# A change to a kernel

A Trainium2 kernel in Tile for eight cores. Each change is traced through the code before it is run; then its result is given, and at the end why.

## The inputs

From the reference program:

~~~python
D_MODEL = 1024
BATCH = 1
SEQ = 1024
DEPTH = 1
CONV_WIDTH = D_MODEL // 2
CONV_K = 3
N_HEADS = 4
HEAD_DIM = D_MODEL // 16
V_DIM = 2 * HEAD_DIM
ATTN_WIDTH = N_HEADS * V_DIM
N_BRANCH = 2
D_FF = 4 * D_MODEL
Q_BLOCK = 128
EPS = 1e-6
IN_WIDTH = 3 * CONV_WIDTH + 3 * ATTN_WIDTH + N_BRANCH * D_MODEL
kernel_name = "hybrid_shortconv_diffattn_alibi_encoder"
_drawn_inputs = setup_float32
def setup_float32(seed: int = 0) -> dict:
    key = jax.random.key(0)
    ks = jax.random.split(key, 12)
    f32 = jnp.float32
    n = lambda k, shp: jax.random.normal(k, shp, dtype=f32)
    return {
        "x": n(ks[0], (BATCH, SEQ, D_MODEL)),
        "w_in": n(ks[1], (DEPTH, D_MODEL, IN_WIDTH)) * D_MODEL ** -0.5,
        "b_gate": 0.01 * n(ks[2], (DEPTH, N_BRANCH, D_MODEL)),
        "conv_w": n(ks[3], (DEPTH, CONV_K, CONV_WIDTH)) * CONV_K ** -0.5,
        "w_conv_out": n(ks[4], (DEPTH, CONV_WIDTH, D_MODEL)) * CONV_WIDTH ** -0.5,
        "lambda_qk": 0.1 * n(ks[5], (DEPTH, 4, HEAD_DIM)),
        "subln_g": 1.0 + 0.02 * n(ks[6], (DEPTH, V_DIM)),
        "w_attn_out": n(ks[7], (DEPTH, ATTN_WIDTH, D_MODEL)) * ATTN_WIDTH ** -0.5,
        "w_o": n(ks[8], (DEPTH, D_MODEL, D_MODEL)) * D_MODEL ** -0.5,
        "norm_g": 1.0 + 0.02 * n(ks[9], (DEPTH, 4, D_MODEL)),
        "w_ff1": n(ks[10], (DEPTH, D_MODEL, D_FF)) * D_MODEL ** -0.5,
        "w_ff2": n(ks[11], (DEPTH, D_FF, D_MODEL)) * D_FF ** -0.5,
    }
def setup_float32(seed=0):
    import zlib
    import numpy as np
    out = dict(_drawn_inputs(seed))
    spreads = {}
    factors = {'b_gate': 8.0, 'subln_g': 5.575}
    for name, (base, spread) in spreads.items():
        noise = np.random.default_rng([zlib.crc32(name.encode()), seed]).standard_normal(out[name].shape)
        drawn = base * np.exp(spread * noise) if base else spread * noise
        out[name] = __import__('jax').numpy.asarray(drawn.astype(out[name].dtype))
    for name, factor in factors.items():
        out[name] = (out[name] * factor).astype(out[name].dtype)
    return out
def setup_inputs():
    return {k: jnp.asarray(v).astype(jnp.bfloat16) for k, v in setup_float32(0).items()}
~~~

## The kernel

This version passes the check below.

~~~python
import numpy as np
import ml_dtypes
import concourse.bass as bass
from concourse import mybir
from concourse.replica_groups import (
    CoreAddress,
    get_dma_mask_from_physical,
    logical_to_physical_core_id,
)
BF = mybir.dt.bfloat16
F32 = mybir.dt.float32
AF = mybir.ActivationFunctionType
ALU = mybir.AluOpType
AX = mybir.AxisListType
DEPTH = 4
GROUPS = [list(range(8))]
NH = 4
EPS = 1e-6
def input_shard_spec():
    return {}
def _tables():
    bf = ml_dtypes.bfloat16
    ident = np.eye(128, dtype=np.float32).astype(bf)
    qaug = np.zeros((33, 1024), np.float32)
    kaug = np.zeros((NH, 33, 1024), np.float32)
    kaug[:, 32, :] = 1.0
    dd = np.zeros((NH, 128, 128), np.float32)
    a = np.arange(128, dtype=np.float32)
    for r in range(8):
        sl = slice(r * 128, (r + 1) * 128)
        qaug[3 * r, sl] = 1.0
        qaug[3 * r + 1, sl] = 1.0
        qaug[3 * r + 2, sl] = a
    for h in range(NH):
        s = 2.0 ** (-8.0 * (h + 1) / NH)
        dd[h] = -s * np.abs(a[:, None] - a[None, :])
        for r in range(8):
            for kb in range(8):
                if r == kb:
                    continue
                sg = 1.0 if r > kb else -1.0
                sl = slice(kb * 128, (kb + 1) * 128)
                kaug[h, 3 * r, sl] = sg * s * a
                kaug[h, 3 * r + 1, sl] = sg * s * 128.0 * (kb - r)
                kaug[h, 3 * r + 2, sl] = -sg * s
    return ident, qaug.astype(bf), kaug.astype(bf), dd.astype(bf)
def kernel(tc, ins, outs):
    nc = tc.nc
    x, out = ins["x"][0], outs[0][0]
    w_in, b_gate, conv_w = ins["w_in"][0], ins["b_gate"][0], ins["conv_w"][0]
    w_co, lqk, subg = ins["w_conv_out"][0], ins["lambda_qk"][0], ins["subln_g"]
    w_ao, w_o, ng = ins["w_attn_out"][0], ins["w_o"][0], ins["norm_g"][0]
    w1, w2 = ins["w_ff1"][0], ins["w_ff2"][0]
    ident_np, qaug_np, kaug_np, dd_np = _tables()
    ident_d = nc.inline_tensor(ident_np, name="identtab")
    qaug_d = nc.inline_tensor(qaug_np, name="qaugtab")
    kaug_d = nc.inline_tensor(kaug_np.reshape(NH * 33, 1024), name="kaugtab")
    q_ = np.arange(128)
    pair_d = nc.inline_tensor((q_[:, None] % 64 == q_[None, :] % 64).astype(np.float32), name="pairtab")
    dd_d = nc.inline_tensor(dd_np.reshape(NH * 128, 128), name="ddtab")
    V, S, G, T, Y = nc.vector, nc.scalar, nc.gpsimd, nc.tensor, nc.sync
    ET = mybir.EngineType
    from contextlib import ExitStack
    with ExitStack() as st:
        cst = st.enter_context(tc.sbuf_pool(name="cst", bufs=1))
        big = st.enter_context(tc.sbuf_pool(name="big", bufs=1))
        wts = st.enter_context(tc.sbuf_pool(name="wts", bufs=1))
        act = st.enter_context(tc.sbuf_pool(name="act", bufs=1))
        wk = st.enter_context(tc.sbuf_pool(name="wk", bufs=2))
        pmm = st.enter_context(tc.psum_pool(name="pmm", bufs=5))
        ptr = st.enter_context(tc.psum_pool(name="ptr", bufs=3))
        def mmt(name="mm"):
            return pmm.tile([128, 512], F32, name=name, tag="mm")
        def trt(name="tr"):
            return ptr.tile([128, 1024], BF, name=name, tag="tr")
        def act_t(name="ac"):
            return ptr.tile([128, 512], F32, name=name, tag="tr")
        zr = act.tile([128, 4, 128], BF, name="zr")
        gr = [act.tile([128, 8, 128], BF, name=f"gr{n}") for n in range(2)]
        orv = act.tile([128, 8, 128], BF, name="orv")
        uT = [big.tile([128, 4, 8, 128], BF, name=f"uT{h}", tag=f"b{2 + h}") for h in range(2)]
        ccm = tc.collective(
            replica_groups=GROUPS, shared_outs=[zr[:], gr[0][:], gr[1][:], orv[:], uT[1][:]], sems=5)
        cc = ccm.__enter__()
        st.enter_context(tc.manual_schedule(engines={ET.PE, ET.SP, ET.Activation, ET.DVE, ET.Pool}))
        xr = big.tile([128, 4, 1024], BF, name="xr", tag="b0")
        xown = big.tile([128, 1024], BF, name="xown", tag="b1")
        uown = act.tile([128, 8, 128], BF, name="uown", tag="t4")
        def load_x(i):
            if i < 4:
                Y.dma_start(out=xr[:, i, :], in_=x[i * 128:(i + 1) * 128, :])
            else:
                Y.dma_start(out=xown[:], in_=x[bass.ds((pid & 3) * 128 + 512, 128), :])
        load_x(0)
        pid = Y.partition_id()
        head = pid // 2
        win = wts.tile([128, 8, 704], BF, name="win", tag="win")
        w_in_v = w_in.rearrange("(t p) c -> p t c", p=128)
        bases = {0: 1536, 64: 2048, 256: 512, 320: 0, 384: 1024}
        def load_w(c0, dma=Y.dma_start):
            dma(out=win[:, :, c0:c0 + 64], in_=w_in_v[:, :, bass.ds(pid * 64 + bases[c0], 64)])
        def load_wg(n, dma=Y.dma_start):
            dma(out=win[:, :, 448 + n * 128:576 + n * 128],
                in_=w_in_v[:, :, bass.ds(pid * 128 + 3072 + n * 1024, 128)])
        g0 = cst.tile([128, 8], BF, name="g0")
        ident = cst.tile([128, 128], BF, name="ident")
        S.dma_start(out=ident[:], in_=ident_d[:, :])
        g0r = cst.tile([8, 128], BF, name="g0r")
        S.dma_start(out=g0r[:], in_=ng[0, :].rearrange("(t p) -> t p", p=128))
        load_x(4)
        load_x(1)
        load_w(0)
        load_w(64)
        load_x(2)
        load_x(3)
        Y.dma_start(out=win[:, :, 128:256], in_=w_in_v[:, :, bass.ds(head * 128 + 2560, 128)])
        kT = act.tile([128, 1024], BF, name="kT", tag="t2")
        qT = act.tile([128, 1024], BF, name="qT", tag="t1")
        Y.dma_start(out=qT[64:97, :], in_=qaug_d[:, :])
        Y.dma_start(out=kT[64:97, :], in_=kaug_d[bass.ds(head * 33, 33), :])
        ddt = cst.tile([128, 128], BF, name="ddt")
        Y.dma_start(out=ddt[:], in_=dd_d[bass.ds(head * 128, 128), :])
        bgb = cst.tile([128, 2], BF, name="bgb")
        cwb = cst.tile([128, 3], BF, name="cwb")
        lqb = cst.tile([128, 4, 64], BF, name="lqb")
        sgb = cst.tile([128, 1], BF, name="sgb")
        xo = act.tile([128, 1024], BF, name="xo")
        pairt = cst.tile([128, 128], F32, name="pairt")
        gb3 = cst.tile([128, 512], BF, name="gb3")
        gb = [cst.tile([128, 1024], BF, name=f"gb{gi}") for gi in (1, 2)]
        wco = wts.tile([128, 4, 1024], BF, name="wco")
        wao = wts.tile([128, 4, 1024], BF, name="wao")
        wo = wts.tile([128, 8, 1024], BF, name="wo", tag="wo")
        w1t = [wts.tile([128, 8, 512], BF, name=f"w1_{c}", tag=f"w1_{c}") for c in range(8)]
        wcov = w_co.rearrange("(r t q) c -> t r q c", t=4, q=16)
        waov = w_ao.rearrange("(t p) c -> p t c", p=128)
        wov = w_o.rearrange("(t p) c -> p t c", p=128)
        w1v = w1.rearrange("(t p) c -> p t c", p=128)
        w2v = w2.rearrange("(t p) c -> p t c", p=128)
        flight = []
        def paced(out, in_):
            d = Y.dma_start(out=out, in_=in_)
            if len(flight) >= DEPTH:
                tc.add_manual_dep(d.ins, flight[-DEPTH].ins.name,
                                  mybir.DependencyInfo(mybir.DependencyClass.Sync,
                                                       mybir.DependencyReason.DATA), reason="pace")
            flight.append(d)
        half = cst.tile([128, 1], F32, name="half")
        V.memset(half[:], -0.5)
        inner = act.tile([128, 514], BF, name="inner", tag="t9")
        hcs = act.tile([128, 512], BF, name="hcs")
        V.memset(hcs[:], 0.0)
        warm0 = mmt("warm0")
        for t in range(11):
            T.matmul(warm0[:], hcs[:, 0:128], hcs[:], start=True, stop=True)
        V.memset(inner[0:64, 0:1], 0.0)
        V.memset(inner[64:128, 513:514], 0.0)
        vt = act.tile([128, 8, 130], BF, name="vt", tag="t7")
        V.memset(vt[:, :, 128:130], 1.0)
        def rstd_of(ms_, n, name):
            r = wk.tile([128, n], F32, name=name, tag="rstr", bufs=4)
            t = wk.tile([128, n], F32, name=name + "t", tag="rst")
            G.tensor_scalar(t[:], ms_, EPS, None, ALU.add)
            G.tensor_tensor(r[:], t[:], half[:].broadcast_to([128, n]), ALU.pow)
            return r
        g0f = cst.tile([128, 8], F32, name="g0f")
        def fold(c0, n, ks=range(8)):
            for kt in ks:
                V.tensor_scalar(win[:, kt, c0:c0 + n], win[:, kt, c0:c0 + n], g0f[:, kt:kt + 1], None, ALU.mult)
        sqj = act.tile([128, 1024], BF, name="sqj")
        def x_tile(i):
            return xr[:, i, :] if i < 4 else xown[:]
        def x_stat(i):
            ssq = wk.tile([128, 1], F32, name="ssq", tag="ssq", bufs=4)
            S.activation(sqj[:], x_tile(i), AF.Square, scale=1.0 / 32, accum_out=ssq[:])
            return rstd_of(ssq[:], 1, "rx")
        def x_scale(i, r):
            V.tensor_scalar(x_tile(i), x_tile(i), r[:], None, ALU.mult)
        def x_tr(i):
            xt = x_tile(i)
            p = trt()
            for kt in range(8):
                T.transpose(p[:, kt * 128:(kt + 1) * 128], xt[:, kt * 128:(kt + 1) * 128], ident[:])
            return p
        def x_evac(i, p):
            dst = (uT[0][:, i] if i < 4 else uown[:]).rearrange("p k r -> p (k r)")
            if i in (2, 3):
                return S.activation(dst, p[:], AF.Copy)
            return V.tensor_copy(dst, p[:])
        def proj_mm(p, c0, hf, ts=slice(0, 4), ks=range(8)):
            for kt in ks:
                T.matmul(p[:, ts.start * 128:ts.stop * 128].rearrange("p (j r) -> p j r", r=128),
                         win[:, kt, c0:c0 + 128], uT[hf][:, ts, kt, :], start=(kt == 0), stop=(kt == 7))
        def qk_evac(p, hf):
            sl = slice(hf * 512, (hf + 1) * 512)
            S.activation(qT[0:64, sl], p[0:64, :], AF.Copy, scale=0.125)
            V.tensor_copy(kT[0:64, sl], p[64:128, :])
        def v_mm(p, i):
            hf, t = divmod(i, 4)
            for kt in range(8):
                m = T.matmul(p[:, t * 128:(t + 1) * 128], uT[hf][:, t, kt, :],
                             win[:, kt, 128:256], start=(kt == 0), stop=(kt == 7))
            return m
        def v_evac(p, hf):
            S.activation(vt[:, hf * 4:(hf + 1) * 4, 0:128], p[:].rearrange("p (t c) -> p t c", t=4), AF.Copy)
        def conv_mm(p, c0, ks=range(8)):
            for kt in ks:
                for hf in range(2):
                    T.matmul(p[hf * 64:(hf + 1) * 64, :].rearrange("p (j r) -> p j r", r=128),
                             win[:, kt, c0:c0 + 64], uT[hf][:, :, kt, :],
                             start=(kt == 0), stop=(kt == 7))
        gT = [act.tile([128, 8, 128], BF, name=f"gT{n}") for n in range(2)]
        bgs = cst.tile([128, 2], F32, name="bgs")
        def gate_evac(p, n, hf):
            S.activation(gT[n][:, hf * 4:(hf + 1) * 4, :].rearrange("p a b -> p (a b)"), p[:],
                         AF.Tanh, scale=0.5, bias=bgs[:, n:n + 1])
        def gate_mm(p, n, hf, ks=range(8)):
            return proj_mm(p, 448 + n * 128, hf, ks=ks)
        pq = [mmt(f"pq{hf}") for hf in range(2)]
        pv_ = [mmt(f"pv{hf}") for hf in range(2)]
        rs = {}
        def fold_pool(c0, n, ks=slice(0, 8)):
            m = ks.stop - ks.start
            G.tensor_tensor(win[:, ks, c0:c0 + n], win[:, ks, c0:c0 + n],
                            g0[:, ks].unsqueeze(2).broadcast_to([128, m, n]), ALU.mult)
        def member(arm, r):
            return logical_to_physical_core_id(arm.logical - arm.logical % 8 + r, arm.node_id_4)
        tr = {}
        for i in (0, 4, 1):
            rs[i] = x_stat(i)
        pg0 = trt("g0t")
        T.transpose(pg0[:, 0:8], g0r[:], ident[0:8, 0:8])
        V.tensor_copy(g0[:], pg0[:, 0:8])
        V.tensor_copy(g0f[:], g0[:])
        x_scale(0, rs[0])
        tr[0] = x_tr(0)
        x_evac(0, tr[0])
        x_scale(4, rs[4])
        tr[4] = x_tr(4)
        fold_pool(0, 64)
        x_scale(1, rs[1])
        sent = x_evac(4, tr[4])
        tr[1] = x_tr(1)
        for arm in tc.SwitchCoreId([ET.Pool], n=128):
            me = arm.logical % 8
            peers = [me // 4 * 4 + j for j in range(4)]
            total = 0
            for r in peers:
                peer = member(arm, r)
                to = CoreAddress.from_physical(peer)
                cc.remote_dma(uT[1][:, me % 4], uown[:], remote_sem=cc.sems[4], pid=to.pnc, routing_id=to.rid,
                              dma_engine_mask=get_dma_mask_from_physical(arm.pa.phys, peer))
                total += bin(get_dma_mask_from_physical(peer, arm.pa.phys)).count("1")
            cc.wait_inc(cc.sems[4], total, acquire=[uT[1][:]])
        fold(64, 64)
        x_evac(1, tr[1])
        for i in (2, 3):
            rs[i] = x_stat(i)
        fold_pool(128, 128, slice(4, 8))
        proj_mm(pq[0], 0, 0, slice(0, 1))
        x_scale(2, rs[2])
        tr[2] = x_tr(2)
        x_evac(2, tr[2])
        proj_mm(pq[0], 0, 0, slice(1, 2))
        x_scale(3, rs[3])
        tr[3] = x_tr(3)
        x_evac(3, tr[3])
        fold(128, 128, range(4))
        v_mm(pv_[0], 0)
        proj_mm(pq[0], 0, 0, slice(2, 3))
        v_mm(pv_[0], 1)
        proj_mm(pq[0], 0, 0, slice(3, 4))
        v_mm(pv_[0], 2)
        qk_evac(pq[0], 0)
        v_mm(pv_[0], 3)
        v_evac(pv_[0], 0)
        proj_mm(pq[1], 0, 1)
        qk_evac(pq[1], 1)
        for i in range(4, 8):
            v_mm(pv_[1], i)
        v_evac(pv_[1], 1)
        flight.extend([sent] * DEPTH)
        for c0 in (320, 384, 256):
            load_w(c0, paced)
        load_wg(0, paced)
        Y.dma_start(out=bgb[:], in_=b_gate[:, bass.ds(pid * 128, 128)].rearrange("n p -> p n"))
        for hf in range(2):
            Y.dma_start(out=cwb[hf * 64:(hf + 1) * 64, :],
                        in_=conv_w[:, bass.ds(pid * 64, 64)].rearrange("n p -> p n"))
        load_wg(1, paced)
        Y.dma_start(out=lqb[:].rearrange("p a b -> p (a b)"),
                    in_=lqk.flatten().unsqueeze(0).broadcast_to([128, 256]))
        Y.dma_start(out=sgb[:], in_=subg.rearrange("o p -> p o"))
        fold_pool(320, 128)
        fold_pool(256, 64)
        fold_pool(448, 128)
        fold_pool(576, 128)
        V.tensor_scalar(bgs[:], bgb[:], 0.5, None, ALU.mult)
        cws = cst.tile([128, 3], F32, name="cws")
        V.tensor_copy(cws[:], cwb[:])
        w2t = [None] * 8
        def load_w2(c):
            if c < 6:
                t = big.tile([128, 4, 1024], BF, name=f"w2_{c}", tag=f"b{c}")
            else:
                t = wts.tile([128, 4, 1024], BF, name=f"w2_{c}", tag=f"w1_{c - 6}")
            w2t[c] = t
            for k in range(4):
                paced(t[:, k, :], w2v[:, c * 4 + k, :])
        pT = [big.tile([128, 8, 512], BF, name=f"pT{hf}", tag=f"b{4 + hf}") for hf in range(2)]
        for gi in (1, 2):
            paced(gb[gi - 1][:], ng[gi, :].unsqueeze(0).broadcast_to([128, 1024]))
        Y.dma_start(out=pairt[:], in_=pair_d[:, :])
        for n in range(2):
            Y.dma_start(out=gb3[n * 64:(n + 1) * 64, :],
                        in_=ng[3, n * 512:(n + 1) * 512].unsqueeze(0).broadcast_to([64, 512]))
        paced(xo[:], x[bass.ds(pid * 128, 128), :])
        for t in range(4):
            paced(wco[:, t, :], wcov[t])
        for t in range(4):
            paced(wao[:, t, :], waov[:, t, :])
        for t in range(8):
            paced(wo[:, t, :], wov[:, t, :])
        for c in range(8):
            for k in range(4):
                paced(w1t[c][:, 2 * k:2 * k + 2, :], w1v[:, 2 * k:2 * k + 2, c * 512:(c + 1) * 512])
        load_w2(0)
        load_w2(1)
        mx = act.tile([128, 8, 2], F32, name="mx")
        mneg = act.tile([128, 8], BF, name="mneg")
        def s1(qb):
            for kh in range(2):
                p = mmt("s1")
                inb = (qb // 4 == kh)
                mm = T.matmul(p[:], qT[0:88, qb * 128:(qb + 1) * 128], kT[0:88, kh * 512:(kh + 1) * 512],
                              start=True, stop=not inb)
                if inb:
                    c = (qb % 4) * 128
                    mm = T.matmul(p[:, c:c + 128], ident[:], ddt[:], start=False, stop=True)
                V.reduce_max(mx[:, qb, kh:kh + 1], p[:], axis=AX.X)
            return mm
        def mrow(hf):
            sl = slice(hf * 4, hf * 4 + 4)
            V.tensor_reduce(mneg[:, sl], mx[:, sl, :], AX.X, ALU.max, negate=True)
            p = mmt("mr")
            for t in range(4):
                qb = hf * 4 + t
                T.matmul(p[:, t * 128:(t + 1) * 128], mneg[:, qb:qb + 1].broadcast_to([128, 128]),
                         ident[:], start=True, stop=True)
            S.activation(qT[96:97, hf * 512:hf * 512 + 256], p[96:97, 0:256], AF.Copy)
            V.tensor_copy(qT[96:97, hf * 512 + 256:(hf + 1) * 512], p[96:97, 256:512])
        def s2(hf, kbs):
            for kb in kbs:
                p = mmt("s2")
                inb = (kb // 4 == hf)
                mm = T.matmul(p[:], kT[0:97, kb * 128:(kb + 1) * 128], qT[0:97, hf * 512:(hf + 1) * 512],
                              start=True, stop=not inb)
                if inb:
                    c = (kb % 4) * 128
                    mm = T.matmul(p[:, c:c + 128], ident[:], ddt[:], start=False, stop=True)
                S.activation(pT[hf][:, kb, :], p[:], AF.Exp)
            return mm
        osend = act.tile([128, 8, 128], BF, name="osend")
        def pv(qb):
            hf, t = divmod(qb, 4)
            po = act_t("po")
            for kb in range(8):
                mm = T.matmul(po[:, 0:130], pT[hf][:, kb, t * 128:(t + 1) * 128], vt[:, kb, :],
                              start=(kb == 0), stop=(kb == 7))
            rl = wk.tile([128, 1], F32, name="rl", tag="rl")
            V.reciprocal(rl[:], po[:, 128:129])
            V.tensor_scalar(osend[:, qb, :], po[:, 0:128], rl[:], None, ALU.mult)
            return mm
        g12 = act.tile([128, 1024], BF, name="g12", tag="t6")
        xg2 = act.tile([128, 1024], BF, name="xg2")
        G.tensor_scalar(gb[0][:], gb[0][:], 0.5, None, ALU.mult)
        G.tensor_tensor(g12[:], gb[0][:], gb[1][:], ALU.mult)
        G.tensor_tensor(xg2[:], xo[:], gb[1][:], ALU.mult)
        s1(0)
        s1(1)
        ph = mmt("ph")
        conv_mm(ph, 320, range(0, 4))
        s1(2)
        conv_mm(ph, 320, range(4, 8))
        S.activation(hcs[:], ph[:], AF.Copy)
        s1(3)
        ph = mmt("ph")
        conv_mm(ph, 384, range(0, 4))
        s1(4)
        conv_mm(ph, 384, range(4, 8))
        mrow(0)
        s1(5)
        V.tensor_tensor(inner[:, 1:513], hcs[:], ph[:], ALU.mult)
        V.tensor_copy(inner[0:64, 513:514], inner[64:128, 1:2])
        V.tensor_copy(inner[64:128, 0:1], inner[0:64, 512:513])
        s2(0, range(0, 2))
        pb = mmt("pb")
        conv_mm(pb, 256, range(0, 4))
        s1(6)
        s2(0, range(2, 4))
        conv_mm(pb, 256, range(4, 8))
        bcs = act.tile([128, 512], BF, name="bcs", tag="t3")
        S.activation(bcs[:], pb[:], AF.Copy)
        s1(7)
        s2(0, range(4, 8))
        pg = mmt("pg")
        gate_mm(pg, 0, 0)
        gate_evac(pg, 0, 0)
        mrow(1)
        cv = [act.tile([128, 512], F32, name=f"cv{i}", tag=f"hb{i}") for i in range(2)]
        zT = act.tile([64, 8, 128], BF, name="zT", tag="t8")
        G.tensor_scalar(cv[0][:], inner[:, 0:512], cws[:, 0:1], None, ALU.mult)
        for t in range(1, 3):
            G.tensor_scalar(cv[1][:], inner[:, t:t + 512], cws[:, t:t + 1], None, ALU.mult)
            G.tensor_tensor(cv[0][:], cv[0][:], cv[1][:], ALU.add)
        for hf in range(2):
            sl = slice(hf * 64, (hf + 1) * 64)
            G.tensor_tensor(zT[:, hf * 4:(hf + 1) * 4, :].rearrange("p a b -> p (a b)"), cv[0][sl, :], bcs[sl, :],
                            ALU.mult)
        inc = cc.remote_dma_broadcast_einops(zr[:], zT[:].rearrange("p s f -> p (s f)"),
                                             remote_sem=cc.sems[0],
                                             rearrange="R (t q) (S f) -> S (R q) t f", sizes={"t": 4, "q": 16})
        cc.wait_inc(cc.sems[0], inc, acquire=[zr[:]])
        pv(0)
        pv(1)
        s2(1, range(0, 2))
        pv(2)
        s2(1, range(2, 4))
        pv(3)
        sgs = cst.tile([128, 1], F32, name="sgs")
        V.tensor_scalar(sgs[:], sgb[:], 0.8, None, ALU.mult)
        lp = cst.tile([128, 2, 64], F32, name="lp")
        V.tensor_tensor(lp[:], lqb[:, 0::2, :], lqb[:, 1::2, :], ALU.mult)
        ls = cst.tile([128, 2], F32, name="ls")
        V.reduce_sum(ls[:], lp[:], axis=AX.X)
        le = cst.tile([128, 2], F32, name="le")
        S.activation(le[:], ls[:], AF.Exp)
        neglam = cst.tile([128, 1], F32, name="neglam")
        V.scalar_tensor_tensor(neglam[:], le[:, 1:2], -0.2, le[:, 0:1], ALU.add, ALU.subtract)
        s2(1, range(4, 6))
        s2(1, range(6, 8))
        pg = mmt("pg")
        gate_mm(pg, 0, 1)
        gate_evac(pg, 0, 1)
        inc = cc.remote_dma_broadcast_einops(gr[0][:], gT[0][:], remote_sem=cc.sems[1],
                                             rearrange="R p S f -> S p R f")
        cc.wait_inc(cc.sems[1], inc, acquire=[gr[0][:]])
        for qb in range(4, 8):
            pv(qb)
        inc = cc.remote_dma_broadcast_einops(orv[:], osend[:], remote_sem=cc.sems[3],
                                             rearrange="R p S f -> S p R f")
        cc.wait_inc(cc.sems[3], inc, acquire=[orv[:]])
        for hf in range(2):
            pg = mmt("pg")
            gate_mm(pg, 1, hf)
            gate_evac(pg, 1, hf)
        pyc = [mmt(f"yc{hh}") for hh in range(2)]
        def y_conv(hh):
            for c4 in range(4):
                c = hh * 4 + c4
                for t in range(4):
                    T.matmul(pyc[hh][:, c4 * 128:(c4 + 1) * 128], wco[:, t, c * 128:(c + 1) * 128], zr[:, t, :],
                             start=(t == 0), stop=(t == 3))
        y_conv(0)
        for c in range(2, 6):
            load_w2(c)
        ovw = orv[:].rearrange("p (h j) f -> p h j f", j=2)
        oc = act.tile([128, 4, 128], BF, name="oc")
        V.scalar_tensor_tensor(oc[:], ovw[:, :, 1, :], neglam[:], ovw[:, :, 0, :], ALU.mult, ALU.add)
        osq = act.tile([128, 4, 128], BF, name="osq")
        oss = act.tile([128, 4], F32, name="oss")
        for h in range(4):
            V.scalar_tensor_tensor(osq[:, h, :], oc[:, h, :], 1.0 / 128, oc[:, h, :], ALU.mult, ALU.mult,
                                   accum_out=oss[:, h:h + 1])
        orr = rstd_of(oss[:], 4, "orr")
        inc = cc.remote_dma_broadcast_einops(gr[1][:], gT[1][:], remote_sem=cc.sems[2],
                                             rearrange="R p S f -> S p R f")
        cc.wait_inc(cc.sems[2], inc, acquire=[gr[1][:]])
        ccm.__exit__(None, None, None)
        y_conv(1)
        pt = trt("ot")
        for h in range(4):
            V.tensor_scalar(oc[:, h, :], oc[:, h, :], orr[:, h:h + 1], None, ALU.mult)
            T.transpose(pt[:, h * 128:(h + 1) * 128], oc[:, h, :], ident[:])
        oT = act.tile([128, 4, 128], BF, name="oT")
        V.tensor_scalar(oT[:].rearrange("p a b -> p (a b)"), pt[:, 0:512], sgs[:], None, ALU.mult)
        mg0 = act.tile([128, 8, 128], BF, name="mg0", tag="t8")
        for hh in range(2):
            V.scalar_tensor_tensor(mg0[:, hh * 4:(hh + 1) * 4, :], gr[0][:, hh * 4:(hh + 1) * 4, :], 1.0,
                                   pyc[hh][:].rearrange("p (c f) -> p c f", c=4), ALU.add, ALU.mult)
        mg1 = act.tile([128, 8, 128], BF, name="mg1", tag="t1")
        mg = act.tile([128, 8, 128], BF, name="mg", tag="t2")
        for hh in range(2):
            p = mmt("ya")
            for c4 in range(4):
                c = hh * 4 + c4
                for t in range(4):
                    T.matmul(p[:, c4 * 128:(c4 + 1) * 128], wao[:, t, c * 128:(c + 1) * 128], oT[:, t, :],
                             start=(t == 0), stop=(t == 3))
            sl = slice(hh * 4, (hh + 1) * 4)
            V.scalar_tensor_tensor(mg1[:, sl, :], gr[1][:, sl, :], 1.0,
                                   p[:].rearrange("p (c f) -> p c f", c=4), ALU.add, ALU.mult)
            V.tensor_tensor(mg[:, sl, :], mg0[:, sl, :], mg1[:, sl, :], ALU.add)
        cols = [(0, 512), (512, 384), (896, 128)]
        mp = [act_t("mp0"), act_t("mp1"), mmt("mp2")]
        for t in range(4):
            for n in (0, 1):
                a, w = cols[n]
                T.matmul(mp[n][:, 0:w], mg[:, t, :], wo[:, t, a:a + w], start=(t == 0), stop=False)
        for n in range(3):
            a, w = cols[n]
            for t in range(4 if n < 2 else 0, 8):
                T.matmul(mp[n][:, 0:w], mg[:, t, :], wo[:, t, a:a + w], start=(t == 0), stop=(t == 7))
        hp = [mmt("hp0"), mmt("hp1")]
        for n in range(2):
            for c in range(4):
                T.matmul(hp[n][:, c * 128:(c + 1) * 128], xg2[:, (n * 4 + c) * 128:(n * 4 + c + 1) * 128], ident[:],
                         start=(c == 0), stop=False)
        warm = mmt("warm")
        for t in range(5):
            T.matmul(warm[:], ident[:], wo[:, t, 0:512], start=True, stop=True)
        ms = act.tile([128, 4], F32, name="ms")
        V.memset(ms[:, 3:4], EPS)
        msum = act.tile([128, 1], F32, name="msum")
        m12 = act.tile([128, 1024], BF, name="m12", tag="t3")
        for n in range(3):
            a, w = cols[n]
            S.activation(sqj[:, 0:w], mp[n][:, 0:w], AF.Square, scale=0.5 / 32, accum_out=ms[:, n:n + 1])
            if n == 2:
                V.reduce_sum(msum[:], ms[:], axis=AX.X)
            V.tensor_tensor(m12[:, a:a + w], mp[n][:, 0:w], g12[:, a:a + w], ALU.mult)
        mr = act.tile([128, 1], F32, name="mr")
        G.tensor_tensor(mr[:], msum[:], half[:], ALU.pow)
        hb = [act.tile([128, 512], F32, name=f"hb{g}", tag=f"hb{g}") for g in range(2)]
        hss = act.tile([128, 2], F32, name="hss")
        hT = act.tile([128, 8, 128], BF, name="hT", tag="t4")
        dg = act.tile([128, 128], BF, name="dg")
        V.tensor_scalar(dg[:], ident[:], mr[:], None, ALU.mult)
        for n in range(2):
            for c in range(4):
                T.matmul(hp[n][:, c * 128:(c + 1) * 128], m12[:, (n * 4 + c) * 128:(n * 4 + c + 1) * 128], dg[:],
                         start=False, stop=(c == 3))
        S.activation(hT[:, 4:8, :].rearrange("p a b -> p (a b)"), hp[1][:], AF.Copy)
        V.tensor_copy(hT[:, 0:4, :].rearrange("p a b -> p (a b)"), hp[0][:])
        for g in range(2):
            for n in range(3):
                a, w = cols[n]
                i, b = (0, a) if n == 0 else (1, a - 512)
                dst = hb[g][i * 64:(i + 1) * 64, b:b + w]
                src = slice(g * 64, (g + 1) * 64)
                V.scalar_tensor_tensor(dst, mp[n][src, 0:w], mr[src, :], gb[0][src, a:a + w], ALU.mult, ALU.mult)
                V.tensor_tensor(dst, dst, xo[src, a:a + w], ALU.add)
            S.activation(sqj[:, 0:512], hb[g][:], AF.Square, accum_out=hss[:, g:g + 1])
        aT = wts.tile([128, 32, 128], BF, name="aT", tag="win")
        for c in range(8):
            p = mmt("f1")
            for f in range(4):
                for kt in range(8):
                    T.matmul(p[:, f * 128:(f + 1) * 128], w1t[c][:, kt, f * 128:(f + 1) * 128], hT[:, kt, :],
                             start=(kt == 0), stop=(kt == 7))
            if c == 4:
                ph = act_t("hs")
                T.matmul(ph[:, 0:2], pairt[:], hss[:], start=True, stop=True)
                msh = act.tile([128, 2], F32, name="msh")
                V.tensor_scalar(msh[:], ph[:, 0:2], 1.0 / 1024, EPS, ALU.mult, ALU.add)
                em = act.tile([128, 2], F32, name="em")
                V.scalar_tensor_tensor(em[:], msh[:], EPS, msh[:], ALU.mult, ALU.mult)
            rl_ = wk.tile([128, 512], BF, name="relu", tag="relu")
            S.activation(rl_[:], p[:], AF.Relu)
            V.tensor_tensor(aT[:, c * 4:(c + 1) * 4, :].rearrange("p a b -> p (a b)"), rl_[:], rl_[:], ALU.mult)
        load_w2(6)
        load_w2(7)
        oall = wts.tile([128, 2, 8, 512], BF, name="oall", tag="wo")
        ob = act.tile([128, 2, 512], BF, name="ob", tag="t6")
        fs = act.tile([128, 2], F32, name="fs")
        ccm = tc.collective(replica_groups=GROUPS, shared_outs=[oall[:]], sems=2)
        cc = ccm.__enter__()
        outv = out.rearrange("(r g q) (n c) -> g n q r c", g=2, q=64, n=2)
        def ff2(fp, g, ts):
            for t in ts:
                for n in range(2):
                    T.matmul(fp[n * 64:(n + 1) * 64, :], aT[:, t, g * 64:(g + 1) * 64],
                             w2t[t // 4][:, t % 4, n * 512:(n + 1) * 512], start=(t == 0), stop=(t == 31))
        fps = [mmt(f"fp{g}") for g in range(2)]
        ff2(fps[0], 0, range(16))
        ff2(fps[1], 1, range(16))
        ff2(fps[0], 0, range(16, 32))
        ff2(fps[1], 1, range(16, 22))
        for g in range(2):
            fp = fps[g]
            S.activation(sqj[:, 0:512], fp[:], AF.Square, accum_out=fs[:, g:g + 1])
            fg = act.tile([128, 512], F32, name=f"fg{g}", tag=f"t{1 + g}")
            V.tensor_tensor(fg[:], fp[:], gb3[:], ALU.mult)
            pf = act_t("fst")
            T.matmul(pf[:, 0:1], pairt[:], fs[:, g:g + 1], start=True, stop=True)
            if g == 0:
                ff2(fps[1], 1, range(22, 32))
            fr0 = act.tile([128, 1], F32, name=f"fr0{g}")
            V.tensor_scalar(fr0[:], pf[:, 0:1], 1.0 / 1024, em[:, g:g + 1], ALU.mult, ALU.add)
            fr = act.tile([128, 1], F32, name=f"fr{g}")
            G.tensor_tensor(fr[:], fr0[:], half[:], ALU.pow)
            V.scalar_tensor_tensor(ob[:, g, :], fg[:], fr[:], hb[g][:], ALU.mult, ALU.add)
            for arm in tc.SwitchCoreId([ET.Pool], n=128):
                me = arm.logical % 8
                if me:
                    peer = logical_to_physical_core_id(arm.logical - me, arm.node_id_4)
                    to = CoreAddress.from_physical(peer)
                    mask = get_dma_mask_from_physical(arm.pa.phys, peer)
                    cc.remote_dma(oall[:, g, me, :], ob[:, g, :], remote_sem=cc.sems[g],
                                  pid=to.pnc, routing_id=to.rid, dma_engine_mask=mask)
                else:
                    cc.wait_entry_barrier(synchronizes=[oall[:, g]])
                    total = 0
                    for r in range(1, 8):
                        src = logical_to_physical_core_id(arm.logical + r, arm.node_id_4)
                        total += bin(get_dma_mask_from_physical(src, arm.pa.phys)).count("1")
                    cc.wait_inc(cc.sems[g], total, acquire=[oall[:, g]])
            with tc.If(pid == 0):
                for n in range(2):
                    Y.dma_start(out=outv[g, n, :, 0, :], in_=ob[n * 64:(n + 1) * 64, g, :])
                for n in range(2):
                    Y.dma_start(out=outv[g, n, :, 1:8, :], in_=oall[n * 64:(n + 1) * 64, g, 1:8, :])
        ccm.__exit__(None, None, None)
~~~

## The check

Each version is built for the chip and then run in the instruction-level simulator with its race detector on. The run must end, and the outputs must be finite and agree with the reference within bounds. A version can fail by a data race, a semaphore race, a deadlock, NaN or inf, wrong values, a read of memory that it has not written, or a refusal by the build. The simulator fills memory that was never written with NaN and refuses most reads of bytes that still belong to an earlier tile. Tile gives a tile its slot at its first write; tiles of one tag take their slots in the order in which the code first writes them, while other ready work may be reordered; a deadlock over slots is found when the kernel is built.

## Change 1, to the kernel above

~~~diff
--- before.py
+++ after.py
@@ -78,9 +78,11 @@
         zr = act.tile([128, 4, 128], BF, name="zr")
         gr = [act.tile([128, 8, 128], BF, name=f"gr{n}") for n in range(2)]
         orv = act.tile([128, 8, 128], BF, name="orv")
-        uT = [big.tile([128, 4, 8, 128], BF, name=f"uT{h}", tag=f"b{2 + h}") for h in range(2)]
+        uT = big.tile([128, 8, 8, 128], BF, name="uT", tag="uT")
+        vt = act.tile([128, 8, 130], BF, name="vt")
         ccm = tc.collective(
-            replica_groups=GROUPS, shared_outs=[zr[:], gr[0][:], gr[1][:], orv[:], uT[1][:]], sems=5)
+            replica_groups=GROUPS,
+            shared_outs=[zr[:], gr[0][:], gr[1][:], orv[:], uT[:, 4:8], vt[:]], sems=6)
         cc = ccm.__enter__()
         st.enter_context(tc.manual_schedule(engines={ET.PE, ET.SP, ET.Activation, ET.DVE, ET.Pool}))
         xr = big.tile([128, 4, 1024], BF, name="xr", tag="b0")
@@ -91,9 +93,10 @@
                 Y.dma_start(out=xr[:, i, :], in_=x[i * 128:(i + 1) * 128, :])
             else:
                 Y.dma_start(out=xown[:], in_=x[bass.ds((pid & 3) * 128 + 512, 128), :])
-        load_x(0)
+        S.dma_start(out=xr[:, 0, :], in_=x[0:128, :])
         pid = Y.partition_id()
         head = pid // 2
+        member_pe = T.partition_id() & 1
         win = wts.tile([128, 8, 704], BF, name="win", tag="win")
         w_in_v = w_in.rearrange("(t p) c -> p t c", p=128)
         bases = {0: 1536, 64: 2048, 256: 512, 320: 0, 384: 1024}
@@ -113,14 +116,12 @@
         load_w(64)
         load_x(2)
         load_x(3)
-        Y.dma_start(out=win[:, :, 128:256], in_=w_in_v[:, :, bass.ds(head * 128 + 2560, 128)])
+        bgb = cst.tile([128, 2], BF, name="bgb")
+        Y.dma_start(out=bgb[:], in_=b_gate[:, bass.ds(pid * 128, 128)].rearrange("n p -> p n"))
+        load_wg(0)
         kT = act.tile([128, 1024], BF, name="kT", tag="t2")
         qT = act.tile([128, 1024], BF, name="qT", tag="t1")
-        Y.dma_start(out=qT[64:97, :], in_=qaug_d[:, :])
-        Y.dma_start(out=kT[64:97, :], in_=kaug_d[bass.ds(head * 33, 33), :])
         ddt = cst.tile([128, 128], BF, name="ddt")
-        Y.dma_start(out=ddt[:], in_=dd_d[bass.ds(head * 128, 128), :])
-        bgb = cst.tile([128, 2], BF, name="bgb")
         cwb = cst.tile([128, 3], BF, name="cwb")
         lqb = cst.tile([128, 4, 64], BF, name="lqb")
         sgb = cst.tile([128, 1], BF, name="sgb")
@@ -151,22 +152,20 @@
         hcs = act.tile([128, 512], BF, name="hcs")
         V.memset(hcs[:], 0.0)
         warm0 = mmt("warm0")
-        for t in range(11):
-            T.matmul(warm0[:], hcs[:, 0:128], hcs[:], start=True, stop=True)
+        def warm_up(n):
+            for t in range(n):
+                T.matmul(warm0[:], hcs[:, 0:128], hcs[:], start=True, stop=True)
+        warm_up(7)
         V.memset(inner[0:64, 0:1], 0.0)
         V.memset(inner[64:128, 513:514], 0.0)
-        vt = act.tile([128, 8, 130], BF, name="vt", tag="t7")
-        V.memset(vt[:, :, 128:130], 1.0)
+        vown = act.tile([128, 4, 130], BF, name="vown", tag="t3")
+        V.memset(vown[:, :, 128:130], 1.0)
         def rstd_of(ms_, n, name):
             r = wk.tile([128, n], F32, name=name, tag="rstr", bufs=4)
             t = wk.tile([128, n], F32, name=name + "t", tag="rst")
             G.tensor_scalar(t[:], ms_, EPS, None, ALU.add)
             G.tensor_tensor(r[:], t[:], half[:].broadcast_to([128, n]), ALU.pow)
             return r
-        g0f = cst.tile([128, 8], F32, name="g0f")
-        def fold(c0, n, ks=range(8)):
-            for kt in ks:
-                V.tensor_scalar(win[:, kt, c0:c0 + n], win[:, kt, c0:c0 + n], g0f[:, kt:kt + 1], None, ALU.mult)
         sqj = act.tile([128, 1024], BF, name="sqj")
         def x_tile(i):
             return xr[:, i, :] if i < 4 else xown[:]
@@ -182,108 +181,78 @@
             for kt in range(8):
                 T.transpose(p[:, kt * 128:(kt + 1) * 128], xt[:, kt * 128:(kt + 1) * 128], ident[:])
             return p
-        def x_evac(i, p):
-            dst = (uT[0][:, i] if i < 4 else uown[:]).rearrange("p k r -> p (k r)")
-            if i in (2, 3):
-                return S.activation(dst, p[:], AF.Copy)
-            return V.tensor_copy(dst, p[:])
+        def x_evac(i, p, ks=slice(0, 8)):
+            dst = (uT[:, i] if i < 4 else uown[:])[:, ks]
+            n = ks.stop - ks.start
+            return V.tensor_tensor(dst, p[:].rearrange("p (k r) -> p k r", k=8)[:, ks],
+                                   g0[:, ks].unsqueeze(2).broadcast_to([128, n, 128]), ALU.mult)
         def proj_mm(p, c0, hf, ts=slice(0, 4), ks=range(8)):
             for kt in ks:
                 T.matmul(p[:, ts.start * 128:ts.stop * 128].rearrange("p (j r) -> p j r", r=128),
-                         win[:, kt, c0:c0 + 128], uT[hf][:, ts, kt, :], start=(kt == 0), stop=(kt == 7))
+                         win[:, kt, c0:c0 + 128], uT[:, hf * 4 + ts.start:hf * 4 + ts.stop, kt, :],
+                         start=(kt == 0), stop=(kt == 7))
         def qk_evac(p, hf):
             sl = slice(hf * 512, (hf + 1) * 512)
             S.activation(qT[0:64, sl], p[0:64, :], AF.Copy, scale=0.125)
             V.tensor_copy(kT[0:64, sl], p[64:128, :])
-        def v_mm(p, i):
-            hf, t = divmod(i, 4)
+        def v_mm(p, t):
             for kt in range(8):
-                m = T.matmul(p[:, t * 128:(t + 1) * 128], uT[hf][:, t, kt, :],
-                             win[:, kt, 128:256], start=(kt == 0), stop=(kt == 7))
-            return m
-        def v_evac(p, hf):
-            S.activation(vt[:, hf * 4:(hf + 1) * 4, 0:128], p[:].rearrange("p (t c) -> p t c", t=4), AF.Copy)
+                T.matmul(p[:, t * 128:(t + 1) * 128],
+                         uT[:, bass.ds(member_pe * 4 + t, 1), kt, :].rearrange("p o r -> p (o r)"),
+                         win[:, kt, 128:256], start=(kt == 0), stop=(kt == 7))
         def conv_mm(p, c0, ks=range(8)):
             for kt in ks:
                 for hf in range(2):
                     T.matmul(p[hf * 64:(hf + 1) * 64, :].rearrange("p (j r) -> p j r", r=128),
-                             win[:, kt, c0:c0 + 64], uT[hf][:, :, kt, :],
+                             win[:, kt, c0:c0 + 64], uT[:, hf * 4:(hf + 1) * 4, kt, :],
                              start=(kt == 0), stop=(kt == 7))
         gT = [act.tile([128, 8, 128], BF, name=f"gT{n}") for n in range(2)]
         bgs = cst.tile([128, 2], F32, name="bgs")
         def gate_evac(p, n, hf):
             S.activation(gT[n][:, hf * 4:(hf + 1) * 4, :].rearrange("p a b -> p (a b)"), p[:],
                          AF.Tanh, scale=0.5, bias=bgs[:, n:n + 1])
-        def gate_mm(p, n, hf, ks=range(8)):
-            return proj_mm(p, 448 + n * 128, hf, ks=ks)
+        def gate_mm(p, n, hf, ts=slice(0, 4)):
+            return proj_mm(p, 448 + n * 128, hf, ts)
         pq = [mmt(f"pq{hf}") for hf in range(2)]
-        pv_ = [mmt(f"pv{hf}") for hf in range(2)]
-        rs = {}
-        def fold_pool(c0, n, ks=slice(0, 8)):
-            m = ks.stop - ks.start
-            G.tensor_tensor(win[:, ks, c0:c0 + n], win[:, ks, c0:c0 + n],
-                            g0[:, ks].unsqueeze(2).broadcast_to([128, m, n]), ALU.mult)
         def member(arm, r):
             return logical_to_physical_core_id(arm.logical - arm.logical % 8 + r, arm.node_id_4)
-        tr = {}
+        def p2p(src, dst, sem, size, acquire):
+            for arm in tc.SwitchCoreId([ET.Pool], n=128):
+                me = arm.logical % 8
+                base = me // size * size
+                total = 0
+                for i in range(1, size + 1):
+                    peer = member(arm, base + (me + i) % size)
+                    to = CoreAddress.from_physical(peer)
+                    cc.remote_dma(dst(me % size), src, remote_sem=sem, pid=to.pnc, routing_id=to.rid,
+                                  dma_engine_mask=get_dma_mask_from_physical(arm.pa.phys, peer))
+                    total += bin(get_dma_mask_from_physical(peer, arm.pa.phys)).count("1")
+                cc.wait_inc(sem, total, acquire=[acquire])
+        rs, tr = {}, {}
         for i in (0, 4, 1):
             rs[i] = x_stat(i)
         pg0 = trt("g0t")
         T.transpose(pg0[:, 0:8], g0r[:], ident[0:8, 0:8])
+        warm_up(3)
         V.tensor_copy(g0[:], pg0[:, 0:8])
-        V.tensor_copy(g0f[:], g0[:])
         x_scale(0, rs[0])
         tr[0] = x_tr(0)
-        x_evac(0, tr[0])
+        warm_up(2)
         x_scale(4, rs[4])
         tr[4] = x_tr(4)
-        fold_pool(0, 64)
-        x_scale(1, rs[1])
-        sent = x_evac(4, tr[4])
-        tr[1] = x_tr(1)
-        for arm in tc.SwitchCoreId([ET.Pool], n=128):
-            me = arm.logical % 8
-            peers = [me // 4 * 4 + j for j in range(4)]
-            total = 0
-            for r in peers:
-                peer = member(arm, r)
-                to = CoreAddress.from_physical(peer)
-                cc.remote_dma(uT[1][:, me % 4], uown[:], remote_sem=cc.sems[4], pid=to.pnc, routing_id=to.rid,
-                              dma_engine_mask=get_dma_mask_from_physical(arm.pa.phys, peer))
-                total += bin(get_dma_mask_from_physical(peer, arm.pa.phys)).count("1")
-            cc.wait_inc(cc.sems[4], total, acquire=[uT[1][:]])
-        fold(64, 64)
-        x_evac(1, tr[1])
+        x_evac(0, tr[0], slice(0, 4))
+        x_evac(4, tr[4])
+        p2p(uown[:], lambda m: uT[:, 4 + m], cc.sems[4], 4, uT[:, 4:8])
         for i in (2, 3):
             rs[i] = x_stat(i)
-        fold_pool(128, 128, slice(4, 8))
-        proj_mm(pq[0], 0, 0, slice(0, 1))
-        x_scale(2, rs[2])
-        tr[2] = x_tr(2)
-        x_evac(2, tr[2])
-        proj_mm(pq[0], 0, 0, slice(1, 2))
-        x_scale(3, rs[3])
-        tr[3] = x_tr(3)
-        x_evac(3, tr[3])
-        fold(128, 128, range(4))
-        v_mm(pv_[0], 0)
-        proj_mm(pq[0], 0, 0, slice(2, 3))
-        v_mm(pv_[0], 1)
-        proj_mm(pq[0], 0, 0, slice(3, 4))
-        v_mm(pv_[0], 2)
-        qk_evac(pq[0], 0)
-        v_mm(pv_[0], 3)
-        v_evac(pv_[0], 0)
-        proj_mm(pq[1], 0, 1)
-        qk_evac(pq[1], 1)
-        for i in range(4, 8):
-            v_mm(pv_[1], i)
-        v_evac(pv_[1], 1)
+        sent = x_evac(0, tr[0], slice(4, 8))
         flight.extend([sent] * DEPTH)
+        paced(qT[64:97, :], qaug_d[:, :])
+        paced(kT[64:97, :], kaug_d[bass.ds(head * 33, 33), :])
+        paced(ddt[:], dd_d[bass.ds(head * 128, 128), :])
+        paced(win[:, :, 128:256], w_in_v[:, :, bass.ds(head * 128 + 2560, 128)])
         for c0 in (320, 384, 256):
             load_w(c0, paced)
-        load_wg(0, paced)
-        Y.dma_start(out=bgb[:], in_=b_gate[:, bass.ds(pid * 128, 128)].rearrange("n p -> p n"))
         for hf in range(2):
             Y.dma_start(out=cwb[hf * 64:(hf + 1) * 64, :],
                         in_=conv_w[:, bass.ds(pid * 64, 64)].rearrange("n p -> p n"))
@@ -291,16 +260,44 @@
         Y.dma_start(out=lqb[:].rearrange("p a b -> p (a b)"),
                     in_=lqk.flatten().unsqueeze(0).broadcast_to([128, 256]))
         Y.dma_start(out=sgb[:], in_=subg.rearrange("o p -> p o"))
-        fold_pool(320, 128)
-        fold_pool(256, 64)
-        fold_pool(448, 128)
-        fold_pool(576, 128)
+        x_scale(1, rs[1])
+        tr[1] = x_tr(1)
+        x_evac(1, tr[1])
+        x_scale(2, rs[2])
+        proj_mm(pq[0], 0, 0, slice(0, 1))
+        tr[2] = x_tr(2)
+        x_evac(2, tr[2])
+        x_scale(3, rs[3])
+        proj_mm(pq[0], 0, 0, slice(1, 2))
+        tr[3] = x_tr(3)
+        x_evac(3, tr[3])
         V.tensor_scalar(bgs[:], bgb[:], 0.5, None, ALU.mult)
+        proj_mm(pq[0], 0, 0, slice(2, 3))
+        pg = mmt("pg")
+        for t in range(3):
+            gate_mm(pg, 0, 0, slice(t, t + 1))
+        proj_mm(pq[0], 0, 0, slice(3, 4))
+        qk_evac(pq[0], 0)
+        gate_mm(pg, 0, 0, slice(3, 4))
+        gate_evac(pg, 0, 0)
+        proj_mm(pq[1], 0, 1)
+        qk_evac(pq[1], 1)
+        pv_ = mmt("pv")
+        for t in range(4):
+            v_mm(pv_, t)
+        S.activation(vown[:, :, 0:128], pv_[:].rearrange("p (t c) -> p t c", t=4), AF.Copy)
+        p2p(vown[:], lambda m: vt[:, m * 4:(m + 1) * 4, :], cc.sems[5], 2, vt[:])
         cws = cst.tile([128, 3], F32, name="cws")
         V.tensor_copy(cws[:], cwb[:])
         w2t = [None] * 8
         def load_w2(c):
-            if c < 6:
+            if c == 2:
+                t = big.tile([128, 8, 1024], BF, name="w2_2", tag="uT")
+                w2t[3] = t[:, 4:8]
+                t = t[:, 0:4]
+            elif c == 3:
+                t = w2t[3]
+            elif c < 6:
                 t = big.tile([128, 4, 1024], BF, name=f"w2_{c}", tag=f"b{c}")
             else:
                 t = wts.tile([128, 4, 1024], BF, name=f"w2_{c}", tag=f"w1_{c - 6}")
@@ -403,9 +400,6 @@
         S.activation(bcs[:], pb[:], AF.Copy)
         s1(7)
         s2(0, range(4, 8))
-        pg = mmt("pg")
-        gate_mm(pg, 0, 0)
-        gate_evac(pg, 0, 0)
         mrow(1)
         cv = [act.tile([128, 512], F32, name=f"cv{i}", tag=f"hb{i}") for i in range(2)]
         zT = act.tile([64, 8, 128], BF, name="zT", tag="t8")
~~~

### Trace

1. The hunks in order.
   - Collective: `uT` becomes one tile [128,8,8,128], tag "uT"; `vt` moves up and becomes a shared output; `sems=6`.
   - `load_x(0)` moves to the ACT queue; `member_pe = T.partition_id() & 1` is new.
   - `bgb` and `load_wg(0)` come early; loads of qT/kT augmentation rows, `ddt` and V weights leave this place.
   - `warm_up(n)` replaces the 11 matmuls; `vown` [128,4,130], tag "t3", takes the ones; `fold` and `g0f` go.
   - `x_evac` multiplies by `g0`; proj, conv and gate index the single `uT`; `v_mm` uses a dynamic tile index; `p2p` is new; all prologue order changes.
   - `fold_pool` calls go, gate (0,0) moves up, and V is exchanged over `sems[5]`; `load_w2` puts chunks 2 and 3 into tag "uT".
   - The later gate (0,0) goes.

2. Space. `uT` is 8·8·128·2 = 16384 bytes, equal to the old b2 plus b3 of 8192 each. Nothing printed still takes b2 or b3: `load_w2(2)` and `(3)` go to "uT", `pT` uses b4 and b5. `vt` stays 2080 bytes. `vown` is 1040 bytes in t3, where `m12` already needs 2048. `g0f` goes. There is no growth.

3. Is g0 applied exactly once to every projection? Before, each column range of `win` was folded. Now `x_evac` writes `uT[:, i]` or `uown` with `p * g0[:, ks]` broadcast over the 128 rows. After the transpose, partition p of chunk k holds feature k·128+p, and `g0[p,k]` is ng[0, k·128+p]. q, k, V, the three conv ranges and both gates read `uT`, and no fold remains. Remote tiles come from `uown`, already scaled. The single scaling holds.

4. Operands of that evacuation: `p` in PSUM, `g0` in SBUF. The Trainium skill's PSUM page allows VectorE one tensor input from PSUM; this has one. Output is bf16 in SBUF, all from partition 0. `x_evac(0, …)` is split into 0:4 and 4:8, covering 8 chunks; tiles 1, 2, 3 and 4 take the full default. `g0` is written by `V.tensor_copy(g0[:], pg0[:, 0:8])` before the first use.

5. The first exchange. For core 5, size 4: base 4, me%4 = 1, peers for i = 1..4 are 6, 7, 4, 5. It writes `uT[:, 5]` of each. `xown` holds rows `(pid & 3)*128+512`, row tile 5. All four members fill tiles 4..7. `total` sums the mask from each peer to this core, and each peer sends once. Only these sends meet `sems[4]`. The last trip sends to self, as one of the four trips always did.

6. Can local writes clash with the remote ones? `uT[:, 0:4]` is local, `uT[:, 4:8]` remote, and `acquire=[uT[:, 4:8]]` covers the received half. `pq[1]` reads it after. The later overwrite by `w2_2` comes after `gate_mm(pg, 1, hf)` in the code, and all four arrivals have then been acquired. No late arrival remains.

7. The V exchange. `head = pid // 2`, so cores 2h and 2h+1 hold the same V columns. Member 0 computes row tiles 0..3, member 1 tiles 4..7, by `member_pe * 4 + t`. For core 5: base 4, me%2 = 1, peers 4 then 5, destination `vt[:, 4:8, :]`. Core 4 supplies `vt[:, 0:4, :]`. Both send 130 columns, including the ones from `V.memset(vown[:, :, 128:130], 1.0)`. Every element of `vt` is written, and `acquire=[vt[:]]` precedes `pv(0)`. `sems[5]` has no other user, and six were requested.

8. The dynamic operand. `uT[:, bass.ds(member_pe * 4 + t, 1), kt, :]` is [128,1,128], merged to [128,128]; the merged axis has size 1, so the step is 1. Index range is 0..7. The offset moves along the free dimension, so partitions still come from dim 0. The register belongs to PE, which issues the matmul. Its expression has the same form as `pid & 3` on SP. The conservative read range lies within `uT`, whose tiles are all written or acquired before `v_mm(pv_, 0)`.

9. Does reuse of t3 race? `bcs` is written by ACT while the collective is still open, and `vown` is the source of two Pool remote DMAs. The `wait_inc` counts arrivals here, not departures to the partner, so it alone would not cover the send. Tile's release of a tile depends on all its accessors, and the remote DMA is an accessor: `cc.remote_dma(dst(me % size), src, …)`. If its release covers DMA completion, `bcs` waits for the send. The other tagged sources in this collective, `uown` and `zT`, are reused only after `ccm.__exit__`, so the printed code does not show this case. The bookkeeping inside `remote_dma` is not printed; a small doubt stays.

10. Pool order and deadlock. Pool runs rstd for 0, 4, 1, then sends and waits, then rstd 2, 3. `x_evac(4, …)` on DVE needs only rstd 0 and 4, `g0` and `xown`, none behind that wait. Every core sends before waiting. For V, the send needs `pv_`, which needs the first exchange and `win[:, :, 128:256]`. That load is paced on `sent`, a DVE evacuation of tile 0. There is no cycle.

11. rstr has four slots and five tiles; the fifth (i = 3) needs rs[0] released, which `x_scale(0, rs[0])` gives early. ssq is alike: its fifth needs the first consumed by Pool before the exchange.

12. PSUM "tr": first writes pg0, tr0, tr4, tr1, tr2, tr3 over three slots. tr1 takes pg0's slot after the g0 copy. tr2 waits for evac of tile 4, tr3 for `sent`; both precede in DVE order. "mm": warm0, pq0, pg, pq1, pv_ fill five slots, and s1(0) then takes warm0's, whose last write is `warm_up(2)`. Next, pq0 is freed by `qk_evac`.

13. Accumulation bits. `pq[0]` and `pg` run column slices, each group of eight `kt` complete before the next start in the same bank. A start clears bits but not data, so finished columns survive. `pv_` does the same over t = 0..3. `pg` and `pq[0]` interleave but are separate tiles in separate banks.

14. Pacing and late loads. `flight` begins with four copies of `sent`, so the first four paced loads wait for it. qT/kT rows 64:97 and `ddt` are issued before `s1(0)`, and their readers are tracked. `bgs` needs `bgb`, loaded early without pacing, and comes before `gate_evac(pg, 0, 0)`. `load_wg(1, paced)` lies between hunks and remains. The removed later gate is replaced by the early one, so gT[0][:, 0:4] is still written.

15. `load_w2(2)` sets `w2t[3] = t[:, 4:8]` and keeps `t[:, 0:4]`; `load_w2(3)` reads that view. For c = 2 the rows are w2v 8..11, for c = 3 rows 12..15. `ff2` at t = 12 reads `w2t[3][:, 0]`, the matching piece.

16. Weighing. Every count, index and scale agrees. The riskiest access is the `bcs` write over `vown` in t3 while a send may be in flight; the release rule, which depends on all accessors, orders it. Next is the dynamic stationary operand on PE, legal by its free-dimension offset. The forecast is a pass.

Verdict before the run: it passes the check (chance of passing: 76 in 100).

### Result

The version passed the check.

## Why change 1 passed

A near version read memory that it had not written, or went out of bounds:

~~~text
concourse.bass_interp.WorkerFailure: Worker process crashed during simulation: 3 (exit code 1), 5 (exit code 1), 7 (exit code 1), 8 (exit code 1)
Worker 3 raised RuntimeError: Attempt to read data for sbuf tensor win_134 (id: 15) accessed memory that's uninitialized
(The other workers' errors are in this exception's `raised`, and on stderr.)
~~~

From that version to this one:

~~~diff
--- before.py
+++ after.py
@@ -247,4 +247,18 @@
             rs[i] = x_stat(i)
         sent = x_evac(0, tr[0], slice(4, 8))
+        flight.extend([sent] * DEPTH)
+        paced(qT[64:97, :], qaug_d[:, :])
+        paced(kT[64:97, :], kaug_d[bass.ds(head * 33, 33), :])
+        paced(ddt[:], dd_d[bass.ds(head * 128, 128), :])
+        paced(win[:, :, 128:256], w_in_v[:, :, bass.ds(head * 128 + 2560, 128)])
+        for c0 in (320, 384, 256):
+            load_w(c0, paced)
+        for hf in range(2):
+            Y.dma_start(out=cwb[hf * 64:(hf + 1) * 64, :],
+                        in_=conv_w[:, bass.ds(pid * 64, 64)].rearrange("n p -> p n"))
+        load_wg(1, paced)
+        Y.dma_start(out=lqb[:].rearrange("p a b -> p (a b)"),
+                    in_=lqk.flatten().unsqueeze(0).broadcast_to([128, 256]))
+        Y.dma_start(out=sgb[:], in_=subg.rearrange("o p -> p o"))
         x_scale(1, rs[1])
         tr[1] = x_tr(1)
@@ -274,18 +288,4 @@
         S.activation(vown[:, :, 0:128], pv_[:].rearrange("p (t c) -> p t c", t=4), AF.Copy)
         p2p(vown[:], lambda m: vt[:, m * 4:(m + 1) * 4, :], cc.sems[5], 2, vt[:])
-        flight.extend([sent] * DEPTH)
-        paced(qT[64:97, :], qaug_d[:, :])
-        paced(kT[64:97, :], kaug_d[bass.ds(head * 33, 33), :])
-        paced(ddt[:], dd_d[bass.ds(head * 128, 128), :])
-        paced(win[:, :, 128:256], w_in_v[:, :, bass.ds(head * 128 + 2560, 128)])
-        for c0 in (320, 384, 256):
-            load_w(c0, paced)
-        for hf in range(2):
-            Y.dma_start(out=cwb[hf * 64:(hf + 1) * 64, :],
-                        in_=conv_w[:, bass.ds(pid * 64, 64)].rearrange("n p -> p n"))
-        load_wg(1, paced)
-        Y.dma_start(out=lqb[:].rearrange("p a b -> p (a b)"),
-                    in_=lqk.flatten().unsqueeze(0).broadcast_to([128, 256]))
-        Y.dma_start(out=sgb[:], in_=subg.rearrange("o p -> p o"))
         cws = cst.tile([128, 3], F32, name="cws")
         V.tensor_copy(cws[:], cwb[:])
~~~

The version holds because each projection reads weight columns that an earlier line has loaded. The tightest case is V: `v_mm` reads `win[:, kt, 128:256]`, and the only writer of those columns is `paced(win[:, :, 128:256], ...)`. This change takes that load out of the early Sync loads and puts it after `sent`, but still ahead of the `v_mm` calls, so Tile sees a write followed by a read and makes the PE wait for the DMA.

In the near version the same load stood after `v_mm(pv_, t)` and after the V exchange. Tile then had no earlier write to order the read against, and worker 3 stopped with "Attempt to read data for sbuf tensor win_134 ... uninitialized". The message names the tensor, not the reader; by elimination it is `v_mm`, the only reader of `win` placed before its load. The other columns read that early, 0 to 127 and 448 to 575, come from `load_w(0)`, `load_w(64)` and `load_wg(0)`, which do not differ between the versions. The first kernel was protected by its direct `Y.dma_start(out=win[:, :, 128:256], ...)`, far above its first `v_mm`.

The deciding rule comes from the printed check, which refuses a read of unwritten memory, and from the message.

The trace in hindsight. The forecast was right. Step 10 came nearest: `pv_` "needs the first exchange and `win[:, :, 128:256]`", a load paced on `sent`. It did not state that the load precedes `v_mm` in the code, which is what the near version lacked; step 16 ranked other accesses as riskiest.

Step 10 is false in "then sends and waits": `cc.wait_inc` by default only declares the count and holds no engine, so Pool goes on to the statistics of tiles 2 and 3. Step 11 is false in "five tiles": `rstr` gets six, the sixth being `orr`.

Step 9 rested on unprinted bookkeeping inside `remote_dma`; the simulator reported no race there, and the chip case was not run.

To carry over. When weight loads are moved later to pace them, check for each column range that its load still stands in the code before the first matmul that reads it.
